# A change to a kernel

A Trainium2 kernel in raw Bass for eight cores. Each change is traced through the code before it is run; then its result is given, and at the end why.

## The inputs

From the reference program:

~~~python
D_MODEL = 2048
BATCH = 4
SEQ = 2048
DEPTH = 2
D_MIX = D_MODEL
D_BRANCH = D_MIX // 4
RWKV_HEAD = 64
RWKV_HEADS = D_BRANCH // RWKV_HEAD
RWKV_LORA_W = 64
RWKV_LORA_A = 64
RWKV_GN_EPS = 64e-5
ATT_HEAD = 64
ATT_Q_HEADS = D_BRANCH // ATT_HEAD
ATT_KV_HEADS = 2
ATT_GROUP = ATT_Q_HEADS // ATT_KV_HEADS
WINDOW = 128
ATT_BLOCK = WINDOW
NEG_INF = -1e30
POOL_WINDOWS = (2, 4, 8, 16)
POOL_GROUPS = len(POOL_WINDOWS)
POOL_CH = D_BRANCH // POOL_GROUPS
SGU_CHUNK = 128
SGU_GROUPS = 4
SGU_CH = D_BRANCH // SGU_GROUPS
LN_EPS = 1e-5
NORM_EPS = 1e-6
A_COLS = 3 * D_BRANCH + RWKV_LORA_W + RWKV_LORA_A
B_COLS = D_BRANCH + 2 * ATT_KV_HEADS * ATT_HEAD
C_COLS = D_BRANCH
D_COLS = 2 * D_BRANCH
G_COLS = D_MIX
D_IN = A_COLS + B_COLS + C_COLS + D_COLS + G_COLS
SPLITS = (A_COLS, A_COLS + B_COLS, A_COLS + B_COLS + C_COLS, A_COLS + B_COLS + C_COLS + D_COLS)
def setup_inputs(seed: int = 0) -> dict:
    key = jax.random.key(seed)
    ks = jax.random.split(key, 24)
    L = DEPTH
    nrm = lambda k, shape, s: jax.random.normal(k, shape, jnp.float32) * s
    return {
        'x': nrm(ks[0], (BATCH, SEQ, D_MODEL), 1.0),
        'pre_norm_w': 1.0 + nrm(ks[1], (L, D_MODEL), 0.02),
        'post_norm_w': 1.0 + nrm(ks[2], (L, D_MODEL), 0.02),
        'w_in': nrm(ks[3], (L, D_MODEL, D_IN), D_MODEL ** -0.5),
        'shift_mu': jax.random.uniform(ks[4], (L, A_COLS), jnp.float32),
        'rwkv_w0': jax.random.uniform(ks[5], (L, D_BRANCH), jnp.float32, -4.0, 1.0),
        'rwkv_w_up': nrm(ks[6], (L, RWKV_LORA_W, D_BRANCH), 0.1),
        'rwkv_a0': nrm(ks[7], (L, D_BRANCH), 0.1),
        'rwkv_a_up': nrm(ks[8], (L, RWKV_LORA_A, D_BRANCH), 0.1),
        'rwkv_k_k': 0.85 + nrm(ks[9], (L, D_BRANCH), 0.02),
        'rwkv_k_a': 1.0 + nrm(ks[10], (L, D_BRANCH), 0.02),
        'rwkv_r_k': nrm(ks[11], (L, RWKV_HEADS, RWKV_HEAD), 0.1),
        'rwkv_ln_w': 1.0 + nrm(ks[12], (L, D_BRANCH), 0.02),
        'rwkv_ln_b': nrm(ks[13], (L, D_BRANCH), 0.02),
        'attn_sinks': nrm(ks[14], (L, ATT_Q_HEADS), 0.5),
        'pool_w': nrm(ks[15], (L, POOL_GROUPS, POOL_CH, POOL_CH), POOL_CH ** -0.5),
        'pool_scale': 1.0 + nrm(ks[16], (L, D_BRANCH), 0.02),
        'sgu_norm_w': 1.0 + nrm(ks[17], (L, D_BRANCH), 0.02),
        'sgu_w': nrm(ks[18], (L, SGU_GROUPS, SGU_CHUNK, SGU_CHUNK), 0.5 * SGU_CHUNK ** -0.5),
        'sgu_b': 1.0 + nrm(ks[19], (L, SGU_GROUPS, SGU_CHUNK), 0.02),
        'w_out': nrm(ks[20], (L, D_MIX, D_MODEL), D_MIX ** -0.5),
    }
~~~

## The kernel

This version passes the check below. Parts that the changes do not touch are left out, as marked.

~~~python
import contextlib
import numpy as np
import ml_dtypes
import concourse.bass as bass
import concourse.mybir as mybir
from concourse.bass_utils import run_bass_kernel_spmd
F32 = mybir.dt.float32
BF16 = mybir.dt.bfloat16
AF = mybir.ActivationFunctionType
ALU = mybir.AluOpType
AX = mybir.AxisListType
D = 2048
SEQ = 2048
TB = 512
C0 = -0.6065306597126334
GN_EPS = 64e-5
LN_EPS = 1e-5
NORM_EPS = 1e-6
L = 2
NEG = -1e30
UNITS = [("F", 0, 0), ("F", 1, 0), ("F", 2, 0), ("S", 0, 1), ("F", 3, 0), ("S", 1, 1), ("R", 2, 1), ("R", 3, 1)]
NU = len(UNITS)
ROWS = {0: (0, 1024), 1: (1024, 2048)}
def lay(u):
    return UNITS[u][2]
def full(u):
    return UNITS[u][0] != "S"
def unit(kinds, block, layer):
    return [u for u in range(NU) if UNITS[u][0] in kinds and UNITS[u][1:] == (block, layer)][0]
def beside_light(u):
    return u >= 0 and u + 1 < NU and not full(u + 1)
def first(u):
    return u == 0
def before(u, par=False, layer=False):
    for v in range(u - 1, -1, -1):
        if (lay(v) == lay(u)) if layer else (full(v) and (not par or (u - v) % 2 == 0)):
            return v
    return -1
NT = 72
NW = 3
GCOLS = {}
# ... lines 42 to 58 left out
for _g, _cols in group_cols().items():
    GCOLS[_g] = (_c, len(_cols))
    _c += len(_cols)
NCOL = _c
for _i in range(8):
    GCOLS["O%d" % _i] = (256 * _i, 256)
GNAMES = list(GCOLS)
FULL_ONLY = ("gn1", "gn2", "yt", "ldo", "o1", "o2", "o3", "S", "T", "V", "OT", "kp", "bd", "pm", "dn", "sg", "zp")
CHAIN = ("hb", "z0", "sv", "post")
def ok(u):
    return 0 <= u < NU
def window(w):
    s = [[] for _ in range(NT)]
    small = [[] for _ in range(NT)]
    def put(t, u, *stage):
        if ok(u) and (full(u) or stage[0] not in FULL_ONLY):
            (s if stage[0] in CHAIN else small)[t].append((stage[0], u) + stage[1:])
# ... lines 76 to 98 left out
        for i, at in enumerate((5, 6, 7)):
            put(t + at, u, "pb", p, i)
        put(t + 8 + 2 * (w < 0 and p == 0), u, "pc", p)
    put(49 if w >= 0 else 48, w + 1, "lo")
    back, light = ok(w - 1) and full(w - 1), ok(w) and not full(w)
    gat = ok(w - 1) and UNITS[w - 1][0] == "R"
    if light:
        post = ((33, 40, 41, 42), (33, 42, 43, 44), (44, 44, 45, 46), (46, 46, 47, 48))
    else:
        post = ((20, 26, 27, 28), (20, 28, 29, 30), (29 + 2 * gat, 30, 31, 32 + gat), (31 + 2 * gat, 32, 33, 34 + gat))
    for i, (a, b, c, d) in enumerate(post):
        put(a, w - 1, "ldo", i)
        put(b, w - 1, "o1", i)
        put(c, w - 1, "o2", i)
        put(d, w - 1, "o3", i)
    gat = ok(w + 1) and UNITS[w + 1][0] == "R"
    if w < 0:
        pre = ((33, 34, 35, 37), (33, 36, 37, 39), (33, 38, 39, 41), (33, 40, 41, 43))
# ... lines 117 to 144 left out
WORK = {"z0": 512, "sv": 1280, "post": 1536, "ltrb": 1024, "akrk": 1024, "lt": 512, "tk": 768, "yt": 256, "lora": 1024, "pc": 520, "S": 1024,
        "T": 1024, "V": 1024, "OT": 512, "n3": 2048, "bd": 1024, "pm": 512, "sg": 512}
CHUNK = 8192
def dense(w):
    back, light = ok(w - 1) and full(w - 1), ok(w) and not full(w)
    gat = ok(w + 1) and UNITS[w + 1][0] == "R"
    r = lambda t: t if back else 0
    d = [(w, "A2a", 2, 0, 5), (w, "A2b", 1, 0, 9), (w - 1, "GA1", 2, 3, 5), (w, "A3a", 2, 10, 14), (w, "A3b", 1, 10, 18)]
    d += [(w - 1, "O%d" % i, 2, 6, 39 if light else 25) for i in range(8)]
    d += [(w, "X1", 2, 0, 25)] * first(w)
    d += [(w, "Q0", 2, r(26), 29), (w, "Q1", 2, r(26), 30), (w, "C0", 2, r(31), 34), (w, "C1", 2, r(31), 35), (w, "V0", 2, r(35), 40), (w, "V1", 2, r(35), 42),
          (w, "U0", 2, r(35), 47), (w, "U1", 2, r(35), 49)]
    d += [(w + 1, "X0", 2, 33 if light else 47 + gat, 48), (w + 1, "A0a", 2, 50, 52), (w + 1, "A0b", 1, 50, 55), (w + 1, "A1a", 2, 57 if w < 0 else 56, 60), (w + 1, "A1b", 1, 57 if w < 0 else 56, 63)]
    d += [(w, "GA0", 2, 39, 71), (w, "GC0", 2, 45, 71), (w, "GC1", 2, 45, 71), (w + 1, "X1", 2, 33 if light else 48, 71)][:4 if w >= 0 else 3]
    d += [(w, g, 2, 57, 71) for g in ("GD0", "GD1")] + [(w, g, 2, 66, 71) for g in ("GB0", "GB1")]
    return [x for x in d if ok(x[0])]
def parts(u, g, c):
    if full(u):
        return [CHUNK // 4] * 4
    if (g, c) == ("X0", 0) or g[0] == "A" and (g[2], c) != ("a", 0):
        return [CHUNK // 4] * 4
    last = UNITS[u][1] == 1
    if g[0] == "A":
        return [16] if last else []
    if g[0] == "X":
        return [1024, 1024] if last else []
    if g[0] == "C" and c == 1:
        return [2048, 2048] if last else []
    return []
def deal(w, s, small):
    todo = []
    for u, g, cnt, lo, hi in dense(w):
        for c in range(cnt):
            n = parts(u, g, c)
            todo += [(lo, hi, n[i], u, g, c, i, len(n)) for i in range(len(n))]
    used = [sum(WORK.get(st[0], 0) for st in s[t] + small[t]) for t in range(NT)]
    total = sum(x[2] for x in todo)
    level = 0
    while sum(max(0, level - x) for x in used) < total:
        level += 64
    given = aim = 0
    last = None
    for t in range(NT):
        aim += max(0, level - used[t])
        due = 0
        for hi in sorted({x[1] for x in todo}):
            due = max(due, sum(x[2] for x in todo if x[1] <= hi) / (max(hi, t) - t + 1))
        amount = max(due, aim - given)
        mine, got = [], 0
        while todo:
            x = min((x for x in todo if x[0] <= t), key=lambda x: (x[3:5] != last, x[1]), default=None)
            if x is None or got + x[2] / 2 > amount and min(y[1] for y in todo) > t:
                break
            todo.remove(x)
            last = x[3:5]
            got += x[2]
            mine.append(x)
        given += got
        line = []
        for x in mine:
            line.append([("mm",) + x[3:]])
            if x[6] == x[7] - 1:
                line[-1].append(("ch",) + x[3:6])
        rest = small[t]
        n, m = len(line), len(rest)
        for i in range(max(n, m)):
            for y in line[i * n // max(n, m):(i + 1) * n // max(n, m)]:
                s[t] += y
            s[t] += rest[i * m // max(n, m):(i + 1) * m // max(n, m)]
    assert not todo, (w, todo)
    return s
STAGES = [st for w in range(-1, NU + 1) for sl in window(w) for st in sl]
JL = list(dict.fromkeys((st[1], st[2]) for st in STAGES if st[0] == "mm"))
J = {ug: j for j, ug in enumerate(JL)}
FIRST_ONLY = ("X0", "A0a", "A0b", "A1a", "A1b")
FIRST = {}
for _j, (_u, _g) in enumerate(JL):
    FIRST.setdefault((lay(_u), _g), _j)
KEPT = dict(FIRST)
for _g in FIRST_ONLY:
    KEPT[0, _g] = J[1, _g]
FIRSTC, LASTC, LASTIN = {}, {}, {}
for st in STAGES:
    if st[0] == "ch":
        FIRSTC.setdefault((st[1], st[2]), st[3])
        LASTC[st[1], st[2]] = st[3]
        if st[2][0] != "O":
            LASTIN[st[1]] = st[1:]
BANK, LASTUSE = {}, {}
def deal_banks():
    users, out = [], {}
    for n, st in enumerate(STAGES):
        if st[0] == "mm":
            if st[4] == 0:
                users.append((n, ("ch",) + st[1:4]))
        elif st[0] == "ch":
            out[st] = n
        else:
            mine = []
            if st[0] in ("S", "T", "V", "OT", "bd", "pm", "sg"):
                mine = [st]
            elif st[0] == "lora":
                mine = [("LW",) + st[1:], ("LA",) + st[1:]]
            elif st[0] == "pc":
                mine = [("SS",) + st[1:]] + ([("BO",) + st[1:]] if full(st[1]) else [])
            elif st[0] == "n3":
                mine = [("NT",) + st[1:] + (h,) for h in range(2)]
            for x in mine:
                users.append((n, x))
                out[x] = n
    held = [None] * 3
    for n, x in users:
        b = min(range(3), key=lambda b: -1 if held[b] is None else out[held[b]])
        assert held[b] is None or out[held[b]] <= n, (x, held)
        BANK[x], LASTUSE[x] = b, held[b]
        held[b] = x
deal_banks()
GATES = [st[1:] for st in STAGES if st[0] == "ch" and st[2][0] == "G"]
GN = {x: n for n, x in enumerate(GATES)}
CB = {}
# ... lines 265 to 269 left out
NCB = _o
MU, W0, A0, KK, KA, RK, PSC, SNW, LNW, LNB = 0, 13, 17, 21, 25, 29, 33, 37, 41, 45
NPC = 49
OMU, OKA, NKK, MUF, HKK = 0, 13, 17, 21, 34
NDC = 38
# ... lines 275 to 278 left out
    def put(name, v):
        cb[:, slice(*CB[name])] = v
# ... lines 281 to 313 left out
class Sig:
    def __init__(self, nc, stack, name, by=1):
        self.name = name
        self.by = by
        self.sem = stack.enter_context(nc.semaphore("s_" + name))
        self.n = 0
        self.at = {}
    def hit(self, *step):
        self.n += self.by
        self.at[step] = self.n
        return self.sem, self.by
    def mark(self, *step):
        self.at[step] = self.n
class Queue:
    def __init__(self, e):
        self.e = e
        self.past = {}
    def wait_ge(self, sig, *step):
        n = sig.at.get(step, 0)
        if n > self.past.get(sig.name, 0):
            self.e.wait_ge(sig.sem, n)
            self.past[sig.name] = n
class Dry:
    def __getattr__(self, name):
        return lambda *a, **k: self
def prevG(u, g):
    return (u, g - 1) if g else (u - 1, 7)
def nextG(u, g):
    return (u, g + 1) if g < 7 else (u + 1, 0)
def prevP(u, p):
    return (u, p - 1) if p else (u - 1, 3)
def build():
    nc = bass.Bass("TRN2", target_bir_lowering=False)
    stack = contextlib.ExitStack()
    def din(name, shape, dt=F32):
        return nc.dram_tensor(name, list(shape), dt, kind="ExternalInput").ap()
# ... lines 350 to 368 left out
    out_d = nc.dram_tensor("out", [1024, D], F32, kind="ExternalOutput").ap()
    wsc = nc.dram_tensor("wsc", [L, len(GNAMES), 128, 16 * 256], BF16).ap()
    xs_d = [nc.dram_tensor("xs%d" % i, [1024, D], F32).ap() for i in range(2)]
    def sb(name, shape, dt=F32, stk=stack):
        return stk.enter_context(nc.sbuf_tensor("s_" + name, list(shape), dt))
    hT = [sb("hT%d" % i, [128, 16, TB], BF16) for i in range(2)]
    yT = sb("yT", [128, 16, TB], BF16)
    wbuf = [sb("wbuf%d" % i, [128, 16 * 256], BF16) for i in range(NW)]
# ... lines 377 to 402 left out
    AR = [sb("AR%d" % p, [128, 4, 2, 128], BF16) for p in range(4)]
    BT = [sb("BT%d" % p, [128, TB], BF16) for p in range(4)]
    KT = [sb("KT%d" % p, [128, TB], BF16) for p in range(4)]
    vSb = [sb("vSb%d" % p, [128, TB], BF16) for p in range(4)]
    bv = [sb("bv%d" % p, [128, TB], BF16) for p in range(4)]
# ... lines 408 to 413 left out
    LR = [sb("LR%d" % i, [128, 2, 2, 256], BF16) for i in range(2)]
    AKR = [sb("AKR%d" % i, [128, 2, 2, 256], BF16) for i in range(2)]
    L0 = sb("L0", [128, 4, 128], BF16)
    TK = [sb("TK%d" % i, [128, 3, 256], BF16) for i in range(2)]
# ... lines 418 to 439 left out
    sq = sb("sq", [128, TB], BF16)
# ... lines 441 to 446 left out
    PT = [sb("PT%d" % i, [128, 4, 2, 128], BF16) for i in range(2)]
# ... lines 448 to 456 left out
    PS = [stack.enter_context(nc.psum_tensor("ps%d" % i, [128, 512], F32)) for i in range(8)]
    S0, S1, S2, PA, PB = PS[0:5]
    PR = PS[5:8]
    def xin(u, i):
        return o[:, i, :] if u == 0 and i >= 2 else xt[i % 2][:, :]
    def xres(u, i):
        return yT[:, 8 * (i % 2):8 * (i % 2) + 8, :].rearrange("p k t -> p (k t)").bitcast(F32) if beside_light(u) else xt[i % 2][:, :]
    def C_(name, a=0, b=None):
        lo, hi = CB[name]
        return cb[:, lo + a:(hi if b is None else lo + b)]
    def pc(u, off, n=1):
        l = lay(u)
        return pcol[:, l * NPC + off: l * NPC + off + n]
    def dc(u, off, n=1):
        l = lay(u)
        return dcol[:, l * NDC + off: l * NDC + off + n]
    SIGS = []
    def sig(name, by=1):
        s = Sig(nc, stack, name, by)
        SIGS.append(s)
        return s
    p_ch, a_ch, v_ch = sig("pe_chunk"), sig("act_chunk"), sig("dve_chunk")
    p_ln, a_ln, v_ln, g_ln = sig("pe_lane"), sig("act_lane"), sig("dve_lane"), sig("pool_lane")
    p_pr, a_pr, v_pr = sig("pe_prep"), sig("act_prep"), sig("dve_prep")
    p_at, a_at, v_at, g_at = sig("pe_att"), sig("act_att"), sig("dve_att"), sig("pool_att")
    p_nm, a_nm, v_nm, g_nm = sig("pe_norm"), sig("act_norm"), sig("dve_norm"), sig("pool_norm")
# ... lines 483 to 486 left out
    d_w = [sig("dma_w%d" % i, 16) for i in range(NW)]
    d_cast = [sig("dma_cast%d" % i, 16) for i in range(NW)]
    d_scr = [sig("dma_scratch%d" % i, 16) for i in range(NW)]
    d_x = [sig("dma_x%d" % i, 16) for i in range(2)]
    d_xs = [sig("dma_first_x%d" % i, 16) for i in range(2)]
    d_gx = [sig("dma_gather%d" % i, 16) for i in range(2)]
    d_o = [sig("dma_out%d" % i, 16) for i in range(2)]
    d_pw, d_br, d_fb = sig("dma_normw", 16), sig("dma_sgub", 16), sig("dma_bfirst", 16)
    def bank(*user):
        return PR[BANK[user]]
    def wait_bank(q, *user):
        if LASTUSE[user] is None:
            return
        k, a = LASTUSE[user][0], LASTUSE[user][1:]
        if k == "ch":
            if a[1][0] == "A" or a[1:] == ("X0", 0):
                q.wait_ge(v_ch, *a)
            else:
                q.wait_ge(a_ch, *a)
        elif k == "LW":
            q.wait_ge(a_pr, *a, "sgw")
        elif k == "LA":
            q.wait_ge(a_pr, *a, "av")
        elif k == "SS":
            q.wait_ge(v_pr, *a, "bmax")
        elif k == "BO":
            q.wait_ge(v_pr, *a, "bv")
        elif k == "S":
            q.wait_ge(a_at, *a, "x")
# ... lines 516 to 521 left out
        elif k == "NT":
            q.wait_ge(a_nm, *a, "hT")
        elif k == "bd":
            q.wait_ge(a_pl, *a, "pd")
# ... lines 526 to 529 left out
    def wait_yT(q, u):
        v = before(u)
        q.wait_ge(p_ch, v, "O7", 1)
        if beside_light(v):
            for i in (2, 3):
                q.wait_ge(d_o[i % 2], v, i)
    def pe_chunk(q, u, g, c, part, of):
        e = q.e
        j = J[u, g]
        W = GCOLS[g][1]
        wt = wbuf[j % NW][:, 0:16 * W].rearrange("p (k n) -> p k n", k=16)
        if part == 0:
            q.wait_ge(d_cast[j % NW], j)
            q.wait_ge(d_w[j % NW], j)
            if g[0] == "O":
                q.wait_ge(v_ch, u, "GA1", 1)
            else:
                q.wait_ge(a_nm, u, 3, 1, "hT")
            wait_bank(q, "ch", u, g, c)
        P = bank("ch", u, g, c)
        h = hT[u % 2]
# ... lines 551 to 557 left out
        elif not full(u) and (g, c) == ("X1", 1):
            for k in ks:
                mm = e.matmul(P[:, 0:128], lhsT=h[:, k, 384:512], rhs=wt[:, k, 128:256], start=(k == 0), stop=(k == 15))
        elif not full(u) and g[0] == "X" and (g, c) != ("X0", 0):
            for k in ks:
                mm = e.matmul(P[:, 0:128], lhsT=wt[:, k, c * 128:(c + 1) * 128], rhs=h[:, k, 384:512], start=(k == 0), stop=(k == 15))
        elif g[0] in "OCV":
            src = yT if g[0] == "O" else h
            ii, k0 = part // 2, 8 * (part % 2)
            i = 2 * c + ii
            for k in range(k0, k0 + 8):
                mm = e.matmul(P[:, ii * 256:(ii + 1) * 256], lhsT=src[:, k, i * 128:(i + 1) * 128], rhs=wt[:, k, :], start=(k == 0), stop=(k == 15))
        elif (g, c) == ("X1", 1):
            i = part
# ... lines 572 to 576 left out
        if part == of - 1:
            mm.then_inc(*p_ch.hit(u, g, c))
    def pe_prep(q, kind, u, p):
        e, l = q.e, lay(u)
        if kind == "lora":
            q.wait_ge(a_pr, u, "lora")
            q.wait_ge(v_pr, u, "lora")
            q.wait_ge(v_set, "wl")
            cs = slice(p * 128, (p + 1) * 128)
            wait_bank(q, "LW", u, p)
            e.matmul(bank("LW", u, p)[:, :], lhsT=wl[0:64, l, cs], rhs=lora_t[0:64, :], start=True, stop=True).then_inc(*p_pr.hit(u, p, "w"))
            wait_bank(q, "LA", u, p)
            e.matmul(bank("LA", u, p)[:, :], lhsT=wl[64:128, l, cs], rhs=lora_t[64:128, :], start=True, stop=True).then_inc(*p_pr.hit(u, p, "a"))
        elif kind == "pc":
            q.wait_ge(a_pr, u, p, "sq")
            wait_bank(q, "SS", u, p)
            for ch in range(4):
                mm = e.matmul(bank("SS", u, p)[:, ch * 2:ch * 2 + 2], lhsT=sq[:, ch * 128:(ch + 1) * 128], rhs=C_("hsel"), start=True, stop=True)
            mm.then_inc(*p_pr.hit(u, p, "ss"))
            if not full(u):
                p_pr.mark(u, p, "bo")
                return
            q.wait_ge(v_pr, u, p, "rkp")
            wait_bank(q, "BO", u, p)
            e.matmul(bank("BO", u, p)[:, :], lhsT=C_("bones"), rhs=rkp[:, :], start=True, stop=True).then_inc(*p_pr.hit(u, p, "bo"))
    def pe_lane(q, kind, u, g, k=0):
        e = q.e
# ... lines 604 to 608 left out
        G, M = (u, g), prevG(u, g)
# ... lines 610 to 681 left out
        elif kind == "post":
            q.wait_ge(v_ln, G, "Z", 6)
            q.wait_ge(v_ln, G, "TB")
            U = Zt[1]
# ... lines 686 to 695 left out
            N = nextG(u, g)
# ... lines 697 to 711 left out
    def pe_att(q, kind, u, i, g=0, e_=0):
# ... lines 713 to 715 left out
        if kind == "S":
# ... lines 717 to 725 left out
            P = bank("S", u, i, g, e_)
# ... lines 727 to 740 left out
        elif kind == "T":
            q.wait_ge(a_at, u, i, g, 1, "x")
            wait_bank(q, "T", u, i, g)
            P = bank("T", u, i, g)[:, :].bitcast(BF16)
# ... lines 745 to 750 left out
        elif kind == "V":
# ... lines 752 to 754 left out
            P = bank("V", u, i)
# ... lines 756 to 766 left out
        elif kind == "OT":
            q.wait_ge(v_at, u, i, "ot")
            wait_bank(q, "OT", u, i)
            P = bank("OT", u, i)[:, :].bitcast(BF16)
# ... lines 771 to 773 left out
    def pe_norm(q, u, i):
        q.wait_ge(v_nm, u, i, "xn")
        xb = xin(u, i).bitcast(BF16)
        for h in range(2):
            wait_bank(q, "NT", u, i, h)
            P = bank("NT", u, i, h)[:, :].bitcast(BF16)
            for k in range(8):
                c0 = (h * 8 + k) * 128
                mm = q.e.transpose(P[:, k * 128:(k + 1) * 128], xb[:, c0:c0 + 128], C_("ident"))
            mm.then_inc(*p_nm.hit(u, i, h))
    def pe_pool(q, kind, u, g):
        e, l = q.e, lay(u)
        if kind == "bd":
            q.wait_ge(a_ch, u, "C1", 1)
            wait_bank(q, "bd", u, g)
            P = bank("bd", u, g)
# ... lines 790 to 814 left out
    def pe_sgu(q, u, g):
        e, l = q.e, lay(u)
        q.wait_ge(v_sg, u, 3, "vn")
        q.wait_ge(v_set, "wsT1")
        wait_bank(q, "sg", u, g)
        for i in range(4):
            mm = e.matmul(bank("sg", u, g)[:, i * 128:(i + 1) * 128], lhsT=vtok[:, i, g * 128:(g + 1) * 128], rhs=wsT[:, l, g, :], start=True, stop=True)
        mm.then_inc(*p_sg.hit(u, g))
# ... lines 823 to 825 left out
        for st in STAGES:
# ... lines 827 to 841 left out
    def shift_of(g, c):
        if g == "X0":
            return 12, tr
        p = int(g[1])
        return (8 + p, tv) if g[2] == "b" else ((p, tr), (4 + p, tk_))[c]
    def act_chunk(q, u, g, c):
        e, par = q.e, u % 2
        P = bank("ch", u, g, c)
# ... lines 850 to 909 left out
    def act_prep(q, kind, u, p=0, half=0):
# ... lines 911 to 940 left out
        elif kind == "pb" and half == 0:
            q.wait_ge(v_ch, u, "A%da" % p, 1)
            q.wait_ge(p_pr, pp[0], pp[1], "ss")
            e.activation(out=sq[:, :], in_=tk_[:, :], func=AF.Square, scale=pc(u, KK + p)).then_inc(*a_pr.hit(u, p, "sq"))
    def act_lane(q, kind, u, g, k=0):
        e = q.e
        b = g % 2
        G, M = (u, g), prevG(u, g)
# ... lines 949 to 963 left out
    def act_att(q, kind, u, i, g=0, e_=0):
        e = q.e
        alone = first(u) and i == 0
        if kind == "S":
            P = bank("S", u, i, g, e_)
# ... lines 969 to 995 left out
    def act_norm(q, kind, u, i):
        e = q.e
        if kind in ("n1", "o1"):
            if kind == "n1":
                q.wait_ge(d_xs[i % 2] if u == 0 and i >= 2 else d_x[i % 2], u, i, "n")
                q.wait_ge(d_gx[i % 2], u, i, "n")
                if u > 1:
                    q.wait_ge(p_ch, *LASTIN[u - 2])
                src = xin(u, i)
                n = i
            else:
                q.wait_ge(a_ch, u, "O7", 1)
                src = o[:, i, :]
                n = 4 + i
            q.wait_ge(v_nm, u - 1 if kind == "n1" else before(u), i, kind)
            if kind == "o1" and beside_light(u):
                q.wait_ge(a_nm, u, i - 1, "o1")
                q.wait_ge(p_at, u, 3, 1, 1, "S")
                junk = qTb[:, :, :].rearrange("p c (k t) -> p (c k) t", k=4)
            else:
                junk = hT[u % 2][:, :, i * 128:(i + 1) * 128]
            e.activation(out=junk, in_=src.rearrange("p (k t) -> p k t", k=16), func=AF.Square, scale=float(D) ** -0.5,
                         accum_out=nsm[:, n, 0:1]).then_inc(*a_nm.hit(u, i, kind))
        elif kind == "n3":
            for h in range(2):
                q.wait_ge(p_nm, u, i, h)
                q.wait_ge(a_nm, u, i, "n1")
                e.copy(out=hT[u % 2][:, h * 8:(h + 1) * 8, i * 128:(i + 1) * 128],
                       in_=bank("NT", u, i, h)[:, :].bitcast(BF16).rearrange("p (k t) -> p k t", k=8)).then_inc(*a_nm.hit(u, i, h, "hT"))
    def act_prog(q):
        q.wait_ge(d_cst, "all")
        for st in STAGES:
# ... lines 1028 to 1044 left out
    def dve_set(q):
        e = q.e
        q.wait_ge(d_cst, "all")
        for l in range(L):
            o0, d0 = l * NPC, l * NDC
            e.tensor_scalar(out=dcol[:, d0 + OMU:d0 + OMU + 13], in0=pcol[:, o0 + MU:o0 + MU + 13], scalar1=-1.0, scalar2=1.0, op0=ALU.mult, op1=ALU.add)
            e.tensor_scalar(out=dcol[:, d0 + OKA:d0 + OKA + 4], in0=pcol[:, o0 + KA:o0 + KA + 4], scalar1=-0.5, scalar2=1.0, op0=ALU.mult, op1=ALU.add)
            e.tensor_scalar(out=dcol[:, d0 + HKK:d0 + HKK + 4], in0=pcol[:, o0 + KK:o0 + KK + 4], scalar1=0.5, scalar2=None, op0=ALU.mult).then_inc(*v_set.hit("ka%d" % l))
            q.wait_ge(v_set, "ka%d" % l)
            for c0, c1 in ((W0, W0 + 8), (KA, KA + 4)):
                e.tensor_scalar(out=pcol[:, o0 + c0:o0 + c1], in0=pcol[:, o0 + c0:o0 + c1], scalar1=0.5, scalar2=None, op0=ALU.mult)
            e.tensor_scalar(out=dcol[:, d0 + NKK:d0 + NKK + 4], in0=pcol[:, o0 + KK:o0 + KK + 4], scalar1=-1.0, scalar2=None, op0=ALU.mult)
        e.tensor_scalar(out=dcol[:, NDC + MUF:NDC + MUF + 13], in0=pcol[:, NPC + MU:NPC + MU + 13], scalar1=flag[:, 0:1], scalar2=None, op0=ALU.mult)
        e.tensor_scalar(out=nsk[:, :], in0=sk[:, :], scalar1=-1.0, scalar2=None, op0=ALU.mult).then_inc(*v_set.hit("cols"))
        q.wait_ge(v_set, "cols")
    def dve_stage(q):
        e = q.e
        q.wait_ge(d_stg, "all")
        e.tensor_copy(out=poolw[:].rearrange("p l g n -> p l (g n)"), in_=stg[1][:]).then_inc(*v_set.hit("poolw"))
        for l in range(L):
            e.tensor_tensor(out=wsT[:, l, :, :].rearrange("p g i -> p (g i)"), in0=stg[2][:, l, :], in1=triu[:, :], op=ALU.mult).then_inc(*v_set.hit("wsT%d" % l))
    def dve_chunk(q, u, g, c):
        e, l = q.e, lay(u)
        P = bank("ch", u, g, c)
        if not full(u) and g[0] == "A" and g[2] == "a" and c == 0:
            ci = int(g[1])
            q.wait_ge(p_ch, u, g, c)
            e.tensor_copy(out=carry[:, l, ci:ci + 1], in_=P[:, 0:1]).then_inc(*v_ch.hit(u, g, c))
        elif g[0] == "A" or (g, c) == ("X0", 0):
# ... lines 1074 to 1104 left out
    def dve_prep(q, kind, u, p=0, half=0):
# ... lines 1106 to 1166 left out
    def dve_lane(q, kind, u, g, k=0):
# ... lines 1168 to 1171 left out
        G, M = (u, g), prevG(u, g)
# ... lines 1173 to 1228 left out
        elif kind == "gn1":
            M = M if full(M[0]) else (before(u), 7)
# ... lines 1231 to 1242 left out
        elif kind == "gn2":
            M = M if full(M[0]) else (before(u), 7)
# ... lines 1245 to 1250 left out
        elif kind == "yt":
            q.wait_ge(p_ln, G, "yt")
            q.wait_ge(v_pr, u, pr[1], "bv")
            for pi in range(2):
                p = pr[pi]
# ... lines 1256 to 1258 left out
    def dve_att(q, kind, u, i, g=0, e_=0):
# ... lines 1260 to 1285 left out
    def dve_norm(q, kind, u, i):
        e = q.e
        if kind in ("n1", "o1"):
            n = i if kind == "n1" else 4 + i
            q.wait_ge(a_nm, u, i, kind)
            q.wait_ge(g_nm, u - 1 if kind == "n1" else before(u), i, kind)
            e.tensor_scalar(out=nsm[:, n, 2:3], in0=nsm[:, n, 0:1], scalar1=NORM_EPS, scalar2=None, op0=ALU.add)\
                .then_inc(*v_nm.hit(u, i, kind))
        elif kind == "n2":
            q.wait_ge(g_nm, u, i, "n1")
            q.wait_ge(d_pw, u, "pre")
            q.wait_ge(a_nm, u, i, "n1")
            e.scalar_tensor_tensor(out=xin(u, i).bitcast(BF16)[:, 0:D], in0=xin(u, i), scalar=nsm[:, i, 3:4], in1=pw[:, :], op0=ALU.mult, op1=ALU.mult)\
                .then_inc(*v_nm.hit(u, i, "xn"))
        elif kind == "o2":
            q.wait_ge(g_nm, u, i, "o1")
            q.wait_ge(d_pw, u, "post")
            e.scalar_tensor_tensor(out=o[:, i, :], in0=o[:, i, :], scalar=nsm[:, 4 + i, 3:4], in1=pw[:, :], op0=ALU.mult, op1=ALU.mult)\
                .then_inc(*v_nm.hit(u, i, "o2"))
        elif kind == "o3":
            q.wait_ge(v_nm, u, i, "o2")
            q.wait_ge(d_x[i % 2], u, i, "o")
            q.wait_ge(d_gx[i % 2], u, i, "o")
            e.tensor_tensor(out=xres(u, i), in0=xres(u, i), in1=o[:, i, :], op=ALU.add).then_inc(*v_nm.hit(u, i, "o3"))
    def dve_prog(q):
        e = q.e
        dve_set(q)
        q.wait_ge(g_set, "state")
        for st in STAGES:
            kind, a = st[0], st[1:]
            if kind == "ch":
                dve_chunk(q, *a)
            elif st == ("lo", 0):
                dve_prep(q, kind, *a)
                q.wait_ge(d_wl, "all")
                e.tensor_copy(out=wl[:], in_=stg[0][:]).then_inc(*v_set.hit("wl"))
            elif st == ("akrk", 0, 0):
                dve_lane(q, kind, *a)
                dve_stage(q)
            elif kind in ("lo", "pa", "pb", "pc"):
                dve_prep(q, kind, *a)
            elif kind in ("ltrb", "akrk", "tk", "hb", "sv", "post", "gn1", "gn2", "yt"):
                dve_lane(q, kind, *a)
            elif kind in ("S", "V"):
                dve_att(q, kind, *a)
            elif kind in ("n1", "n2", "o1", "o2", "o3"):
                dve_norm(q, kind, *a)
            elif kind == "pm":
                u, g = a
                q.wait_ge(p_pl, u, g, "pm")
                wait_yT(q, u)
                e.tensor_scalar(out=yT[:, 8 + g, :], in0=bank("pm", u, g)[:, :], scalar1=pc(u, PSC + g), scalar2=None, op0=ALU.mult).then_inc(*v_pl.hit(u, g, "y"))
            elif kind == "dn" and a[2] == 0:
                u, i = a[:2]
                q.wait_ge(a_ch, u, "V1", i // 2)
                q.wait_ge(v_sg, *((u, i - 1, "mv") if i else (before(u), 3, "vn")))
                e.bn_stats(out=dst6[:, :], in_=vraw[:, i, :]).then_inc(*v_sg.hit(u, i, "st"))
                q.wait_ge(v_sg, u, i, "st")
                e.bn_aggr(out=dmv[:, i, :], in_=dst6[:, :]).then_inc(*v_sg.hit(u, i, "mv"))
                q.wait_ge(v_sg, u, i, "mv")
                q.wait_ge(g_sg, before(u), i)
                e.tensor_scalar(out=dve_[:, i:i + 1], in0=dmv[:, i, 1:2], scalar1=LN_EPS, scalar2=None, op0=ALU.add).then_inc(*v_sg.hit(u, i, "ve"))
            elif kind == "dn":
                u, i = a[:2]
                q.wait_ge(g_sg, u, i)
                q.wait_ge(v_nm, before(u), 3, "o3")
                e.tensor_scalar(out=vtok[:, i, :], in0=vraw[:, i, :], scalar1=dmv[:, i, 0:1], scalar2=drs[:, i:i + 1], op0=ALU.subtract, op1=ALU.mult)\
                    .then_inc(*v_sg.hit(u, i, "vn"))
            elif kind == "sg":
                u, g = a
                q.wait_ge(p_sg, u, g)
                q.wait_ge(d_br, u)
                q.wait_ge(p_pl, u, 3, "bd")
                q.wait_ge(v_sg, u, g - 1, "y")
                e.scalar_tensor_tensor(out=sT[:, :].rearrange("p (i t) -> p i t", i=4), in0=bank("sg", u, g)[:, :].rearrange("p (i t) -> p i t", i=4),
                                       scalar=pc(u, SNW + g), in1=brep[:, g:g + 1, :].to_broadcast([128, 4, 128]), op0=ALU.mult, op1=ALU.add)\
                    .then_inc(*v_sg.hit(u, g, "s"))
                q.wait_ge(v_sg, u, g, "s")
                q.wait_ge(a_ch, u, "U%d" % (g // 2), g % 2)
                wait_yT(q, u)
                e.tensor_tensor(out=yT[:, 12 + g, :], in0=sT[:, :], in1=ug[g][:, :], op=ALU.mult).then_inc(*v_sg.hit(u, g, "y"))
    def pool_cast(q, j):
        if j >= len(JL):
            return
        u, g = JL[j]
        l = lay(u)
        if not FIRST[l, g] <= j <= KEPT[l, g]:
            return
        if j >= NW:
            q.wait_ge(p_ch, *JL[j - NW], LASTC[JL[j - NW]])
            q.wait_ge(d_scr[j % NW], j - NW)
        c0, W = GCOLS[g]
        src = (wout_d if g[0] == "O" else win_d)[l, :, 16 * c0:16 * (c0 + W)]
        q.e.dma_start(out=wbuf[j % NW][:, 0:16 * W], in_=src).then_inc(*d_cast[j % NW].hit(j))
    def pool_prog(q):
        e = q.e
# ... lines 1382 to 1387 left out
        for st in STAGES:
# ... lines 1389 to 1405 left out
            elif kind == "gn1":
                G = a
                M = prevG(*G)
# ... lines 1409 to 1416 left out
            elif kind == "kp":
                u, l = a[0], lay(a[0])
                q.wait_ge(p_at, u, 0, "V")
                q.wait_ge(a_ch, u, "X1", 1)
                e.tensor_copy(out=vprev[:, l, :], in_=vcur[u % 2][:, 3, :])
                e.tensor_copy(out=kprev[:, l, :, :], in_=kcur[u % 2][:, :, 384:512]).then_inc(*g_at.hit(u, "kp"))
            elif kind == "zp":
                u, l = a[0], lay(a[0])
                q.wait_ge(p_pl, u, 3, "bd")
                q.wait_ge(a_ch, u, "C1", 1)
                e.tensor_copy(out=zprev[:, l, :], in_=ztok[:, 3, :]).then_inc(*g_pl.hit(u, "zp"))
            elif kind in ("ldo", "ldn"):
                u, i = a
                if UNITS[u][0] == "R":
                    x_wait(q, kind, u, i)
                    r0 = UNITS[u][1] - 2
                    for v in (unit("F", r0, 0), unit("F", r0 + 2, 0)):
                        q.wait_ge(d_o[i % 2], v, i)
                    q.wait_ge(d_cst, "all")
                    e.indirect_dma_start(out=xres(u, i) if kind == "ldo" else xin(u, i), out_offset=None, in_=xs_d[r0][:, :], in_offset=bass.IndirectOffsetOnAxis(ap=idx[:, i:i + 1], axis=0))\
                        .then_inc(*d_gx[i % 2].hit(u, i, kind[2]))
    def sp_load(q, j):
        if j >= len(JL):
            return
        u, g = JL[j]
        l = lay(u)
        f = KEPT[l, g]
        if j <= f:
            return
        W = GCOLS[g][1]
        q.wait_ge(p_ch, *JL[j - NW], LASTC[JL[j - NW]])
        q.wait_ge(d_scr[j % NW], j - NW)
        q.wait_ge(d_scr[f % NW], f)
        q.e.dma_start(out=wbuf[j % NW][:, 0:16 * W], in_=wsc[l, GNAMES.index(g), :, 0:16 * W]).then_inc(*d_w[j % NW].hit(j))
    def rows(d, r, i):
        return d[r * TB + i * 128:r * TB + (i + 1) * 128, :]
    def x_wait(q, kind, u, i):
        if kind == "ldo" and beside_light(u):
            if i < 2:
                q.wait_ge(p_ch, u, "O7", 1)
            else:
                q.wait_ge(d_o[i % 2], u, i - 2)
        elif kind == "ldo":
            if i < 2:
                q.wait_ge(p_pr, u + 1, 3, "bo")
                q.wait_ge(a_pr, u + 1, 3, "sq")
                q.wait_ge(v_pr, u + 1, 3, "bv")
                q.wait_ge(p_nm, u + 1, 3, 1)
            else:
                q.wait_ge(d_o[i % 2], u, i - 2)
        else:
            if i < 2:
                if not beside_light(u - 2):
                    q.wait_ge(d_o[i % 2], u - 2, i + 2)
                q.wait_ge(v_pr, u - 1, 3, "bv")
                q.wait_ge(p_pr, u - 1, 3, "bo")
                q.wait_ge(p_nm, u - 1, 3, 1)
            else:
                q.wait_ge(p_nm, u, i - 2, 1)
    def sp_first(q):
        e = q.e
        for i in range(4):
            e.dma_start(out=xin(0, i), in_=rows(x_d, 0, i)).then_inc(*(d_x if i < 2 else d_xs)[i % 2].hit(0, i, "n"))
            if i == 0:
                for tl, src in ((pcol, pcol_d[:, :]), (sk, sink_d[0:1, :].partition_broadcast(128)), (flag, flag_d[:, :]), (idx, idx_d[:, :]), (distF, distF_d[:, :])):
                    e.dma_start(out=tl[:], in_=src).then_inc(*d_cst.hit())
                d_cst.mark("all")
                e.dma_start(out=pw[:], in_=prew_d[0:1, :].partition_broadcast(128)).then_inc(*d_pw.hit(0, "pre"))
# ... lines 1485 to 1489 left out
    def sp_stage(q):
        e = q.e
        q.wait_ge(d_cast[0], 0)
        for l in range(L):
            for out, in_ in ((stg[1][:, l, :].rearrange("p (g d) -> p g d", g=4), poolw_d[l].rearrange("g c d -> c g d")),
                             (stg[2][:, l, :].rearrange("p (g d) -> p g d", g=4), sguwT_d[l].rearrange("g j i -> j g i"))):
                e.dma_start(out=out, in_=in_).then_inc(*d_stg.hit())
        e.dma_start(out=triu[:], in_=tril_d[:, :]).then_inc(*d_stg.hit())
        d_stg.mark("all")
    def sp_prog(q):
        e = q.e
        sp_first(q)
        for st in STAGES:
            kind, a = st[0], st[1:]
            if kind == "ch":
                u, g, c = a
                l, j = lay(u), J[u, g]
                if j == 0 and c == FIRSTC[u, g]:
                    sp_stage(q)
                if c == FIRSTC[u, g] and KEPT[l, g] == j:
                    W = GCOLS[g][1]
                    q.wait_ge(d_cast[j % NW], j)
                    e.dma_start(out=wsc[l, GNAMES.index(g), :, 0:16 * W], in_=wbuf[j % NW][:, 0:16 * W]).then_inc(*d_scr[j % NW].hit(j))
                if c == LASTC[u, g]:
                    sp_load(q, j + NW)
            elif kind in ("ldo", "ldn") and st[:2] != ("ldn", 0):
                u, i = a
                l = lay(u)
                if i == 0 and kind == "ldo":
                    q.wait_ge(v_nm, u + 2 if beside_light(u) else u + 1, 3, "xn")
                    q.wait_ge(v_nm, before(u), 3, "o2")
                    e.dma_start(out=pw[:], in_=postw_d[l:l + 1, :].partition_broadcast(128)).then_inc(*d_pw.hit(u, "post"))
                elif i == 0:
                    q.wait_ge(v_nm, u - 3, 3, "o2")
# ... lines 1524 to 1527 left out
                if UNITS[u][0] != "R":
# ... lines 1529 to 1531 left out
                    if l:
                        src = rows(xs_d[b % 2], b // 2, i)
                        q.wait_ge(d_o[i % 2], unit("F", b, 0), i)
                    dst = xres(u, i) if kind == "ldo" else xin(u, i)
                    e.dma_start(out=dst, in_=src).then_inc(*d_x[i % 2].hit(u, i, kind[2]))
            elif kind == "o3":
                u, i = a
                q.wait_ge(v_nm, u, i, "o3")
                b = UNITS[u][1]
                e.dma_start(out=rows(out_d, b - 2, i) if lay(u) else rows(xs_d[b % 2], b // 2, i), in_=xres(u, i)).then_inc(*d_o[i % 2].hit(u, i))
            elif kind == "z0" and a[1] == 0 and full(a[0]):
                u, l = a[0], lay(a[0])
# ... lines 1544 to 1554 left out
        for i in range(2):
            q.wait_ge(d_o[i], NU - 1, 2 + i)
    progs = [pe_prog, act_prog, dve_prog, pool_prog, sp_prog]
    for prog in progs:
# ... lines 1559 to 1563 left out
        def _(eng):
            pe_prog(Queue(eng))
        @block.scalar
        def _(eng):
            act_prog(Queue(eng))
        @block.vector
        def _(eng):
            dve_prog(Queue(eng))
        @block.gpsimd
        def _(eng):
            pool_prog(Queue(eng))
        @block.sync
        def _(eng):
            sp_prog(Queue(eng))
    stack.close()
    return nc
_CACHE = {}
def host_layout(inputs):
# ... lines 1582 to 1607 left out
    shared["triu4"] = np.tile(np.triu(np.ones((128, 128), np.float32)), (1, 4))
# ... lines 1609 to 1629 left out
~~~

## The check

Each version is built for the chip and then run in the instruction-level simulator with its race detector on. The run must end, and the outputs must be finite and agree with the reference within bounds. A version can fail by a data race, a semaphore race, a deadlock, NaN or inf, wrong values, a read of memory that it has not written, or a refusal by the build. The simulator fills memory that was never written with NaN and refuses most reads of bytes that still belong to an earlier tile.

## Change 1, to the kernel above

~~~diff
--- before.py
+++ after.py
@@ -63,6 +63,10 @@
 for _i in range(8):
     GCOLS["O%d" % _i] = (256 * _i, 256)
 GNAMES = list(GCOLS)
+for _i in range(5):
+    GCOLS["P%d" % _i] = GCOLS["O%d" % _i]
+def weights(g):
+    return "O" + g[1] if g[0] == "P" else g
 FULL_ONLY = ("gn1", "gn2", "yt", "ldo", "o1", "o2", "o3", "S", "T", "V", "OT", "kp", "bd", "pm", "dn", "sg", "zp")
 CHAIN = ("hb", "z0", "sv", "post")
 def ok(u):
@@ -102,7 +106,9 @@
     put(49 if w >= 0 else 48, w + 1, "lo")
     back, light = ok(w - 1) and full(w - 1), ok(w) and not full(w)
     gat = ok(w - 1) and UNITS[w - 1][0] == "R"
-    if light:
+    if w == NU:
+        post = ((2, 14, 15, 16), (2, 16, 17, 18), (3, 27, 28, 29), (3, 28, 29, 30))
+    elif light:
         post = ((33, 40, 41, 42), (33, 42, 43, 44), (44, 44, 45, 46), (46, 46, 47, 48))
     else:
         post = ((20, 26, 27, 28), (20, 28, 29, 30), (29 + 2 * gat, 30, 31, 32 + gat), (31 + 2 * gat, 32, 33, 34 + gat))
@@ -150,7 +156,11 @@
     gat = ok(w + 1) and UNITS[w + 1][0] == "R"
     r = lambda t: t if back else 0
     d = [(w, "A2a", 2, 0, 5), (w, "A2b", 1, 0, 9), (w - 1, "GA1", 2, 3, 5), (w, "A3a", 2, 10, 14), (w, "A3b", 1, 10, 18)]
-    d += [(w - 1, "O%d" % i, 2, 6, 39 if light else 25) for i in range(8)]
+    if w < NU:
+        d += [(w - 1, "O%d" % i, 2, 6, 39 if light else 25) for i in range(8)]
+    else:
+        d += [(w - 1, "O%d" % i, (0,), 6, 12) for i in range(8)]
+        d += [(w - 1, g, (1,), 13, 25) for g in ("O5", "O6", "O7", "P0", "P1", "P2", "P3", "P4")]
     d += [(w, "X1", 2, 0, 25)] * first(w)
     d += [(w, "Q0", 2, r(26), 29), (w, "Q1", 2, r(26), 30), (w, "C0", 2, r(31), 34), (w, "C1", 2, r(31), 35), (w, "V0", 2, r(35), 40), (w, "V1", 2, r(35), 42),
           (w, "U0", 2, r(35), 47), (w, "U1", 2, r(35), 49)]
@@ -174,7 +184,7 @@
 def deal(w, s, small):
     todo = []
     for u, g, cnt, lo, hi in dense(w):
-        for c in range(cnt):
+        for c in range(cnt) if isinstance(cnt, int) else cnt:
             n = parts(u, g, c)
             todo += [(lo, hi, n[i], u, g, c, i, len(n)) for i in range(len(n))]
     used = [sum(WORK.get(st[0], 0) for st in s[t] + small[t]) for t in range(NT)]
@@ -219,7 +229,7 @@
 FIRST_ONLY = ("X0", "A0a", "A0b", "A1a", "A1b")
 FIRST = {}
 for _j, (_u, _g) in enumerate(JL):
-    FIRST.setdefault((lay(_u), _g), _j)
+    FIRST.setdefault((lay(_u), weights(_g)), _j)
 KEPT = dict(FIRST)
 for _g in FIRST_ONLY:
     KEPT[0, _g] = J[1, _g]
@@ -228,7 +238,7 @@
     if st[0] == "ch":
         FIRSTC.setdefault((st[1], st[2]), st[3])
         LASTC[st[1], st[2]] = st[3]
-        if st[2][0] != "O":
+        if st[2][0] not in "OP":
             LASTIN[st[1]] = st[1:]
 BANK, LASTUSE = {}, {}
 def deal_banks():
@@ -460,6 +470,8 @@
     def xin(u, i):
         return o[:, i, :] if u == 0 and i >= 2 else xt[i % 2][:, :]
     def xres(u, i):
+        if u == NU - 1 and i >= 2:
+            return hT[(u + 1) % 2][:, 8 * (i % 2):8 * (i % 2) + 8, :].rearrange("p k t -> p (k t)").bitcast(F32)
         return yT[:, 8 * (i % 2):8 * (i % 2) + 8, :].rearrange("p k t -> p (k t)").bitcast(F32) if beside_light(u) else xt[i % 2][:, :]
     def C_(name, a=0, b=None):
         lo, hi = CB[name]
@@ -541,7 +553,7 @@
         if part == 0:
             q.wait_ge(d_cast[j % NW], j)
             q.wait_ge(d_w[j % NW], j)
-            if g[0] == "O":
+            if g[0] in "OP":
                 q.wait_ge(v_ch, u, "GA1", 1)
             else:
                 q.wait_ge(a_nm, u, 3, 1, "hT")
@@ -561,8 +573,8 @@
         elif not full(u) and g[0] == "X" and (g, c) != ("X0", 0):
             for k in ks:
                 mm = e.matmul(P[:, 0:128], lhsT=wt[:, k, c * 128:(c + 1) * 128], rhs=h[:, k, 384:512], start=(k == 0), stop=(k == 15))
-        elif g[0] in "OCV":
-            src = yT if g[0] == "O" else h
+        elif g[0] in "OPCV":
+            src = yT if g[0] in "OP" else h
             ii, k0 = part // 2, 8 * (part % 2)
             i = 2 * c + ii
             for k in range(k0, k0 + 8):
@@ -1004,7 +1016,7 @@
                 src = xin(u, i)
                 n = i
             else:
-                q.wait_ge(a_ch, u, "O7", 1)
+                q.wait_ge(a_ch, u, *(("O7", 1) if u < NU - 1 else ("O7", 0) if i < 2 else ("P4", 1)))
                 src = o[:, i, :]
                 n = 4 + i
             q.wait_ge(v_nm, u - 1 if kind == "n1" else before(u), i, kind)
@@ -1369,7 +1381,7 @@
             return
         u, g = JL[j]
         l = lay(u)
-        if not FIRST[l, g] <= j <= KEPT[l, g]:
+        if not FIRST[l, weights(g)] <= j <= KEPT[l, weights(g)]:
             return
         if j >= NW:
             q.wait_ge(p_ch, *JL[j - NW], LASTC[JL[j - NW]])
@@ -1440,18 +1452,21 @@
             return
         u, g = JL[j]
         l = lay(u)
-        f = KEPT[l, g]
+        f = KEPT[l, weights(g)]
         if j <= f:
             return
         W = GCOLS[g][1]
         q.wait_ge(p_ch, *JL[j - NW], LASTC[JL[j - NW]])
         q.wait_ge(d_scr[j % NW], j - NW)
         q.wait_ge(d_scr[f % NW], f)
-        q.e.dma_start(out=wbuf[j % NW][:, 0:16 * W], in_=wsc[l, GNAMES.index(g), :, 0:16 * W]).then_inc(*d_w[j % NW].hit(j))
+        q.e.dma_start(out=wbuf[j % NW][:, 0:16 * W], in_=wsc[l, GNAMES.index(weights(g)), :, 0:16 * W]).then_inc(*d_w[j % NW].hit(j))
     def rows(d, r, i):
         return d[r * TB + i * 128:r * TB + (i + 1) * 128, :]
     def x_wait(q, kind, u, i):
-        if kind == "ldo" and beside_light(u):
+        if kind == "ldo" and u == NU - 1 and i >= 2:
+            q.wait_ge(p_ch, *LASTIN[u - 1])
+            q.wait_ge(a_nm, u - 1, 3, "o1")
+        elif kind == "ldo" and beside_light(u):
             if i < 2:
                 q.wait_ge(p_ch, u, "O7", 1)
             else:
@@ -1506,7 +1521,7 @@
                 l, j = lay(u), J[u, g]
                 if j == 0 and c == FIRSTC[u, g]:
                     sp_stage(q)
-                if c == FIRSTC[u, g] and KEPT[l, g] == j:
+                if c == FIRSTC[u, g] and KEPT[l, weights(g)] == j:
                     W = GCOLS[g][1]
                     q.wait_ge(d_cast[j % NW], j)
                     e.dma_start(out=wsc[l, GNAMES.index(g), :, 0:16 * W], in_=wbuf[j % NW][:, 0:16 * W]).then_inc(*d_scr[j % NW].hit(j))
~~~

### Trace

1. The hunks in order.
 - `GCOLS` gains `P0`..`P4`, aliases of `O0`..`O4`, and `weights` maps P back to O.
 - `window(NU)` has a new `post`: loads `ldo` at slots 2, 2, 3, 3 and `o1` at 14, 16, 27, 28.
 - `dense(NU)` deals O chunks c=0 over slots 6 to 12, then c=1 of O5, O6, O7, P0..P4 over 13 to 25; `deal` accepts tuples.
 - `FIRST`, `KEPT` and the load, cast and scratch lines go through `weights`.
 - `LASTIN` excludes P.
 - `xres(7, 2)` and `xres(7, 3)` move from `xt` to `hT[0]`.
 - `pe_chunk` treats P as O.
 - `o1` of unit 7 waits on `("O7", 0)` for i < 2 and on `("P4", 1)` after.
 - `x_wait` for ldo of unit 7 with i >= 2 waits on the last input matmul and the last `o1` of unit 6, no longer on `d_o`.

2. Names and scratch. `GNAMES = list(GCOLS)` runs before the P entries, so `wsc` keeps its size and `GNAMES.index(weights(g))` finds the O row. `FIRST[l, "O0"]` is set by an earlier layer-1 unit (unit 3 is light and has no O group; unit 6 has). For P0 of unit 7, j exceeds `KEPT[1, "O0"]`, so `pool_cast` returns and `sp_load` reads the kept scratch after `d_scr[f % NW]`. The bytes exist.

3. Weight slots, NW = 3. In `JL` the order is O0..O7, P0..P4. O0..O4 have `LASTC` 0, so O2, O3, O4 free their slots for O5, O6, O7. Those three have `FIRSTC` 0 and `LASTC` 1 and stay resident. At slot 13 `deal` prefers the group equal to `last`, which is O7, so c=1 begins with O7, then O5, O6, P0. Does this order break loading? After O7 c=1, SP loads P2; after O5, P0; after O6, P1. Each waits on its own predecessor's `p_ch`, and PE needs P0 only after O5 and O6 are done. P3 and P4 follow P0 and P1. No cycle appears.

4. Completeness of `o`. Chunk c carries rows i = 2c + ii. All c=0 chunks have deadline 12, and O7 c=0 is the last of them, so a wait on `("O7", 0)` covers rows 0 and 1. P4 is last of the c=1 pass, so `("P4", 1)` covers rows 2 and 3, since `a_ch` is counted by one engine. The column choice for P inside `act_chunk` lies in left-out lines; nothing printed contradicts it.

5. PSUM banks. Users are re-dealt from the new `STAGES`, with the assertion `out[held[b]] <= n`; `wait_bank` takes `a_ch` for the O keys `(u, g, c)`, P included. No second engine gets an unguarded bank here.

6. `hT[0]` as residual buffer. u = 7 gives `(u + 1) % 2 = 0`. The slice is 8 × 512 bf16 = 4096 elements, 2048 float32, 8 KiB; i = 2 takes k 0..7 and i = 3 takes k 8..15, disjoint. The earlier users are unit 6's matmuls, ended by `LASTIN[6]`, and unit 6's `o1` junk on ACT, ended by `(6, 3, "o1")`. Both are waited on. Unit 7 uses `hT[1]`, its own junk included. The memory itself is guarded.

7. Which queue and which semaphore load these rows? Unit 7 is `("R", 3, 1)`, so Pool issues an indirect gather with `.then_inc(*d_gx[i % 2].hit(u, i, kind[2]))`. Row 0 and row 2 both use `d_gx[0]`; row 1 and row 3 both use `d_gx[1]`. Let N be the value of `d_gx[0]` before unit 7's residual loads. Row 0 records N+16 and row 2 records N+32.

8. Can both gathers be in flight? Before, row 2 waited on `d_o[0]` at (7, 0). That store came after `o3` of row 0, and `o3` waited on `d_gx[0]` at N+16. So row 2 could not start before row 0's increments had been consumed. Now row 2's waits are `LASTIN[6]`, `(6, 3, "o1")`, `d_o[0]` for units 1 and 4, and `d_cst`. All are past events. None waits on `d_gx[0]` at N+16, on `v_nm (7, 0, "o3")` or on `d_o (7, 0)`.

9. Does something between them on Pool close it? Row 0 is at slot 2 and row 2 at slot 3; unit 7's `o1` work starts at slot 14, and its first consumer `o3` of row 0 at slot 16. Some Pool lines are left out, but the printed gather branch has no wait on row 0, and any wait on row 0's store at this point would need slot 16's work first.

10. The consumer. DVE in `o3` for row 0 runs `q.wait_ge(d_gx[i % 2], u, i, "o")`, that is `d_gx[0] >= N+16`. Sixteen engines increment separately, and the Trainium skill's DMA page says that two in-flight DMAs sharing one semaphore can fill each other's count, so the wait may pass before the first has fully landed. Being issued on the same Pool queue does not order completion by that page. The wait can be met by a mixture of row 0's and row 2's increments. Rows 1 and 3 repeat this on `d_gx[1]`. By contrast `sp_first`, which issues four loads together, splits them over `d_x` and `d_xs`.

11. The stores. `d_o[0]` now may have (7, 0) and (7, 2) in flight together, but the only later wait is the final total for `(NU - 1, 2 + i)`, which needs every increment. This one is sound. The reuse of `xt[0]` by row 0 after unit 6's store has no printed `d_o` wait for u = 7, since unit 8 is absent; that line is unchanged, left-out lines may order it, and it carries less weight.

12. Weighing. Weight reuse, the halved O pass and the `hT[0]` region hold on the printed lines. The removed `d_o` wait was also what kept one gather per `d_gx` semaphore outstanding; without it the wait for N+16 is ambiguous on every schedule that issues row 2 before row 0's consumer, which the slots enforce. The forecast is a semaphore race on `d_gx`, with a data race on `xt` as a distant second.

Verdict before the run: it fails with a semaphore race (chance of passing: 13 in 100).

### Result

The version failed with a semaphore race.

~~~text
SemaphoreRace: DVE (I-31896) waits for semaphore $144 s_dma_gather0 >= 112, which can be met by Pool (I-32448) (incremented it to 112) and also by Pool (I-32453) (incremented it to 128): on hardware the wait may pass after either.
~~~

## Trying a fix

Steps 8 and 10 found it: 112 on `s_dma_gather0` is unit 7's row 0 (Pool I-32448), 128 its row 2 (I-32453). Row 2 must follow row 0's landing; row 3 likewise. `xt` reuse after unit 6's stores (step 11) also lacks a printed `d_o` wait.

~~~diff
--- before.py
+++ after.py
@@ -1465,4 +1465,5 @@
     def x_wait(q, kind, u, i):
         if kind == "ldo" and u == NU - 1 and i >= 2:
+            q.wait_ge(d_gx[i % 2], u, i - 2, "o")
             q.wait_ge(p_ch, *LASTIN[u - 1])
             q.wait_ge(a_nm, u - 1, 3, "o1")
@@ -1474,4 +1475,6 @@
         elif kind == "ldo":
             if i < 2:
+                if u == NU - 1:
+                    q.wait_ge(d_o[i % 2], u - 1, i + 2)
                 q.wait_ge(p_pr, u + 1, 3, "bo")
                 q.wait_ge(a_pr, u + 1, 3, "sq")
~~~

Pool issues rows 2 and 3 only after rows 0 and 1 have landed, so every increment towards 128 follows those counted by 112. The early loads and the `hT[0]` buffers stay. Both added waits name DMAs issued earlier, so no cycle arises, and no semaphore or memory is added. The remaining risk is a second fault in left-out code, such as how `act_chunk` handles the P groups. Chance of passing: 82 in 100.

The patched version passed the check.

The run confirms the wait on `d_gx`: row 2 is now issued after row 0 has landed, row 3 after row 1, which cures the race, though it was not run on a chip. Given up is the overlap of each pair of gathers, and Pool's later work waits too. A further semaphore for row 2 and another for row 3, used in the gather and in `o3`, would keep the overlap; one shared by rows 2 and 3 would bring the same race back between them. The `d_o` wait was not tested alone.

## Why change 1 failed

The deciding rule is the one from the Trainium skill's DMA page that step 10 uses: two in-flight DMAs sharing one semaphore can fill each other's count, so a wait for the first's count alone may pass before the first has fully landed. Between DMAs on one semaphore, an increment that a wait does not count is safe only when it is ordered after that wait or after the increments that the wait counted. In the first kernel `q.wait_ge(d_o[i % 2], u, i - 2)` gave the first of these orders, through the store of row `i - 2` and its `o3`.

A chip could be harmed: by that page, row 2's early engine increments can fill row 0's count, so `o3` may add into rows of `xt[0]` that have not landed.

The trace in hindsight. The forecast was right. Steps 7 and 8 decided it: the shared `d_gx` and the dropped `d_o` wait. N is 96: four `ldn` gathers and unit 6's two `ldo` gathers come before on `d_gx[0]`, at 16 each.

Step 12's "which the slots enforce" holds with one link it did not name. Pool issues row 2's gather in slot 3, likely ahead of its own `o1` work for row 0 in slot 14 (that Pool line is left out), and DVE's `o2` for row 0 does `q.wait_ge(g_nm, u, i, "o1")` before `o3`. So row 2's gather is issued before DVE's wait, while nothing orders the completions of the two gathers.

Steps 4 and 9 leaned partly on left-out lines, and said so. The result settles step 9's doubt: no unseen Pool line closed the race. The message does not show step 10's `d_gx[1]` twin; the patched version orders both pairs.

Step 11's doubt, `xt[0]` reused without a printed wait on unit 6's store, is not settled by the passing run, since the patched version adds that wait together with the other.

To carry over. When a DMA destination moves to a fresh buffer and its buffer-reuse wait is dropped, check whether that wait also kept a single DMA outstanding on the completion semaphore; if so, the second DMA needs its own semaphore or another wait, unless the only later wait is for the total.
